# A change to a kernel

A Trainium2 kernel in Tile for eight cores. Each change is traced through the code before it is run; then its result is given, and at the end why.

## The inputs

From the reference program:

~~~python
D_MODEL = 1024
BATCH = 1
SEQ = 512
DEPTH = 2
DEC_BATCH = 1
DEC_SEQ = 256
PAST_LEN = 128
GRID_W = 64
CHUNK = 128
A_WIDTH = D_MODEL // 2
A_GROUPS = 4
A_GROUP_DIM = A_WIDTH // A_GROUPS
NA_HEADS = 8
NA_HEAD_DIM = (D_MODEL - A_WIDTH) // NA_HEADS
NA_WIDTH = NA_HEADS * NA_HEAD_DIM
NA_KH_MAX = 8
NA_KW = 16
DIFF_HEADS = 8
DIFF_HEAD_DIM = D_MODEL // DIFF_HEADS // 2
DIFF_WIDTH = DIFF_HEADS * 2 * DIFF_HEAD_DIM
D_FF = 4 * D_MODEL
Q_BLOCK = 128
LN_EPS = 1e-5
DEEPNORM_ALPHA = (2 * DEPTH) ** 0.25
DEEPNORM_BETA = (8 * DEPTH) ** -0.25
kernel_name = "hybrid_gmlp_natten_diffattn_encoder"
_first_inputs = setup_float32
_narrow_inputs = setup_float32
~~~

The reference program's inputs, by name, type and shape, before any split over the cores:

~~~text
x_prompt: bfloat16 [1, 512, 1024]
x_sample: bfloat16 [1, 256, 1024]
l0_w_in: bfloat16 [1024, 2560]
l0_w_out: bfloat16 [1024, 1024]
l0_gate_ln_g: bfloat16 [512]
l0_gate_ln_b: bfloat16 [512]
l0_w_spatial: bfloat16 [4, 128, 128]
l0_b_spatial: bfloat16 [4, 128]
l0_na_rpb: bfloat16 [8, 15, 31]
l0_ln1_g: bfloat16 [1024]
l0_ln1_b: bfloat16 [1024]
l0_w_ff1: bfloat16 [1024, 4096]
l0_w_ff2: bfloat16 [4096, 1024]
l0_ln2_g: bfloat16 [1024]
l0_ln2_b: bfloat16 [1024]
l1_w_in: bfloat16 [1024, 3072]
l1_w_out: bfloat16 [1024, 1024]
l1_lambda_q1: bfloat16 [64]
l1_lambda_k1: bfloat16 [64]
l1_lambda_q2: bfloat16 [64]
l1_lambda_k2: bfloat16 [64]
l1_subln_g: bfloat16 [128]
l1_ln1_g: bfloat16 [1024]
l1_ln1_b: bfloat16 [1024]
l1_w_ff1: bfloat16 [1024, 4096]
l1_w_ff2: bfloat16 [4096, 1024]
l1_ln2_g: bfloat16 [1024]
l1_ln2_b: bfloat16 [1024]
~~~

## The kernel

This version passes the check below. Parts that the changes do not touch are left out, as marked.

~~~python
import math
import ml_dtypes
import numpy as np
from concourse import bass, mybir
from concourse.kernels.custom_comms.operand import DstId, remote_transfer
from concourse.libnrt import PhysicalAddress, get_dma_mask_from_physical, logical_to_physical_core_id
BF = mybir.dt.bfloat16
F32 = mybir.dt.float32
ACT = mybir.ActivationFunctionType
ALU = mybir.AluOpType
AX = mybir.AxisListType
ALPHA = 4 ** 0.25
LAM_INIT = 0.8 - 0.6 * math.exp(-0.3)
EPS = 1e-5
BIG = 3.0e38
NEG = -1.0e9
GROUP = [list(range(8))]
def input_shard_spec():
    eight = ("core_a", "core_b", "hbm")
    return {
        "l0_w_ff1": (None, "hbm"),
        "l0_w_ff2": ("hbm", None),
# ... lines 23 to 29 left out
    }
def send(tc, cc, sem, peers):
    for arm in tc.SwitchCoreId([mybir.EngineType.Pool], n=256):
        me = arm.logical % 8
        todo = peers(me)
        if not todo:
            continue
        per = 16 // len(todo)
        taken, transfers = 0, []
        for rank, dst, src in todo:
            to = arm.logical - me + rank
            phys = logical_to_physical_core_id(to % 128, arm.node_id_4, trn_type="TRN2")
            pa = PhysicalAddress.from_phys(phys)
            free = get_dma_mask_from_physical(arm.pa.phys, phys) & ~taken
            lanes = sum(1 << e for e in [e for e in range(16) if free >> e & 1][:per])
            taken |= lanes
            transfers.append(
                remote_transfer(
                    dst_ids=[DstId(rid=pa.rid, pnc=pa.pnc)],
                    dma_engine_mask=lanes,
                    remote_sem=sem.sem,
                    src=src,
                    dst=dst,
                )
            )
        cc.remote_dma_fused(transfers)
def lanes_of(me, peer):
    return bin(get_dma_mask_from_physical(
        logical_to_physical_core_id(me, 0, trn_type="TRN2"),
        logical_to_physical_core_id(peer, 0, trn_type="TRN2"),
    )).count("1")
def kernel(tc, ins, outs):
    nc = tc.nc
    with tc.sbuf_pool(name="sb", bufs=1) as sb, tc.psum_pool(name="ps", bufs=1) as ps, tc.tile_pool(
        name="dr", bufs=1, space=bass.MemoryType.DRAM
    ) as dr:
        body(tc, nc, sb, ps, dr, ins, outs)
def body(tc, nc, sb, ps, dr, ins, outs):
    E = mybir.EngineType
    with tc.manual_schedule(engines={E.PE, E.Activation, E.DVE, E.Pool, E.SP}):
        Kernel(tc, nc, sb, ps, dr, ins, outs).run()
def after(tc, later, earlier):
    tc.add_manual_dep(
        later.ins,
        earlier.ins.name,
        mybir.DependencyInfo(mybir.DependencyClass.Sync, mybir.DependencyReason.DATA),
        reason="load order",
    )
class Kernel:
    def __init__(self, tc, nc, sb, ps, dr, ins, outs):
        self.tc, self.nc, self.sb, self.ps, self.dr, self.ins, self.outs = tc, nc, sb, ps, dr, ins, outs
        self.pe, self.dve, self.act, self.pool, self.sp = nc.tensor, nc.vector, nc.scalar, nc.gpsimd, nc.sync
        self.bulk = []
    def T(self, shape, dt, name, tag=None, bufs=None):
        kw = {}
        if tag:
            kw["tag"] = tag
        if bufs:
            kw["bufs"] = bufs
        return self.sb.tile(shape, dt, name=name, **kw)
    def bank(self, shape, dt, name):
        return self.ps.tile(shape, dt, name=name, tag="bank", bufs=8)
    def sem(self):
        return self.sems.pop(0)
    def load_bulk(self, out, in_, gate=None, depth=3):
        d = self.sp.dma_start(out=out, in_=in_)
        if gate is not None:
            after(self.tc, d, gate)
        if len(self.bulk) >= depth:
            after(self.tc, d, self.bulk[-depth])
        self.bulk.append(d)
    def wout_chunks(self, l):
        w = self.T([128, 8, 1024], BF, f"wo{l}", tag="wo")
        src = self.ins[f"l{l}_w_out"]
        chunks = []
        for q in range(8):
            if l == 0:
                h, c = q // 4, q % 4
                chunks.append(
                    (
                        w[64 * h : 64 * h + 64, 2 * c : 2 * c + 2],
                        src[512 * h + 128 * c : 512 * h + 128 * c + 128].rearrange("(r p) f -> p r f", p=64),
                    )
                )
            else:
                chunks.append((w[:, q], src[128 * q : 128 * q + 128]))
        return w, chunks
    def w1_chunks(self, l):
        w1, chunks = [], []
        for q in range(8):
            t = self.T([128, 8, 256], BF, f"w1_{l}_{q}", tag=f"w1_{q}")
            for h in range(2):
                src = self.ins[f"l{l}_w_ff1"][512 * h : 512 * h + 512, 256 * q : 256 * q + 256]
                chunks.append((t[:, 4 * h : 4 * h + 4], src.rearrange("(k p) c -> p k c", p=128)))
            w1.append(t)
        return w1, chunks
    def w2_chunks(self, l):
        w2, chunks = [], []
        for q in range(4):
            t = self.T([128, 16, 256], BF, f"w2_{l}_{q}", tag=f"w2_{q}")
            for h in range(4):
                src = self.ins[f"l{l}_w_ff2"][512 * h : 512 * h + 512, 256 * q : 256 * q + 256]
                chunks.append((t[:, 4 * h : 4 * h + 4], src.rearrange("(k p) c -> p k c", p=128)))
            w2.append(t)
        return w2, chunks
    def load_all(self, chunks, gate=None):
        for out, in_ in chunks:
            self.load_bulk(out, in_, gate)
            gate = None
    def warm(self, n):
        pt = self.bank([128, 128], F32, "warm")
        for _ in range(n):
            self.pe.matmul(pt[:], self.ones[:], self.ones[:], start=True, stop=True)
    def stats_mm(self, ysq):
        stat = self.bank([128, 2, 48], F32, "op_stat")
        for m in range(8):
            self.pe.matmul(stat[:], self.ones[:], ysq[:, m], start=(m == 0), stop=(m == 7))
        return stat
    def layer_norm(self, ysq, stat, gain, bias, out):
        dve, act, T = self.dve, self.act, self.T
        mean = stat[:, 0, :]
        m2 = T([128, 48], F32, "ln_m2", bufs=2)
        act.activation(m2[:], mean, ACT.Square)
        d = T([128, 8, 48], BF, "ln_d", bufs=2)
        sl = [slice(0, 4), slice(4, 8)]
        wide = lambda a: a.unsqueeze(1).to_broadcast([128, 4, 48])
        var = T([128, 48], F32, "ln_var", bufs=2)
        dve.scalar_tensor_tensor(var[:], stat[:, 1, :], EPS, m2[:], op0=ALU.add, op1=ALU.subtract)
        lnv = T([128, 48], F32, "ln_lnv", bufs=2)
        act.activation(lnv[:], var[:], ACT.Ln)
        rstd = T([128, 48], BF, "ln_rstd", bufs=2)
        act.activation(rstd[:], lnv[:], ACT.Exp, scale=-0.5)
        for j in sl:
            dve.tensor_tensor(d[:, j], ysq[:, j, 0], wide(mean), op=ALU.subtract)
        for j in sl:
            dve.tensor_tensor(d[:, j], d[:, j], wide(rstd[:]), op=ALU.mult)
            dve.tensor_tensor(d[:, j], d[:, j], gain[:, j], op=ALU.mult)
            dve.tensor_tensor(out[:, j], d[:, j], bias[:, j], op=ALU.add)
    def square(self, ysq, q):
        sl = slice(4 * q, 4 * q + 4)
        if q:
            self.dve.tensor_tensor(ysq[:, sl, 1], ysq[:, sl, 0], ysq[:, sl, 0], op=ALU.mult)
        else:
            self.act.activation(ysq[:, sl, 1], ysq[:, sl, 0], ACT.Square)
    def spread(self, lnc, l):
        out = []
        for v in range(4):
            t = self.T([128, 8, 48], BF, f"ln_w{l}_{v}", tag=f"ln_w{v}")
            c = 32 * l + 8 * v
            self.pool.tensor_copy(t[:], lnc[:, c : c + 8].unsqueeze(2).to_broadcast([128, 8, 48]))
            out.append(t)
        return out
    def out_proj_ln(self, l, rc, wo, xres, cols):
        tc, cc, dve = self.tc, self.cc, self.dve
        def proj(h, q):
            pt = self.bank([128, 4, 48], F32, "op_ps")
            for m in range(4):
                mm = 4 * q + m
                for r in range(8):
                    self.pe.matmul(
                        pt[:, m], wo[:, r, 128 * mm : 128 * mm + 128], rc[:, r, 48 * h : 48 * h + 48], start=(r == 0), stop=(r == 7)
                    )
            return pt
        def evac(h, q, pt):
            sl = slice(4 * q, 4 * q + 4)
            dve.scalar_tensor_tensor(ysq[h][:, sl, 0], xres[h][:, sl], ALPHA, pt[:], op0=ALU.mult, op1=ALU.add)
            self.square(ysq[h], q)
        def norm(h, stat):
            xp = self.x1p[l][h]
            self.layer_norm(ysq[h], stat, cols[0], cols[1], xp[:, 0])
            s = self.sem()
            send(tc, cc, s, lambda me: [(me ^ 1, xp[:, 1], xp[:, 0])])
            cc.wait_inc(s, 16, acquire=[xp[:, 1]])
        ysq = [self.T([128, 8, 2, 48], BF, "op_ysq", bufs=2) for h in range(2)]
        p = proj(0, 0)
        evac(0, 0, p)
        evac(0, 1, proj(0, 1))
        p = proj(1, 0)
        stat = self.stats_mm(ysq[0])
        p1 = proj(1, 1)
        norm(0, stat)
        self.warm(14)
        def second():
            evac(1, 0, p)
            evac(1, 1, p1)
            norm(1, self.stats_mm(ysq[1]))
        return second
    def ffn(self, l, w1, w2, cols, dst, second, each, late, started=None, between=None):
        tc, cc, pe, act, dve, T = self.tc, self.cc, self.pe, self.act, self.dve, self.T
        hid = T([128, 16, 2, 2, 48], BF, f"h{l}", tag="h")
        def up(h, sides, q, n):
            xp = self.x1p[l][h]
            m = len(sides)
            pt = self.bank([128, n, m, 48], F32, "f1_ps")
            for k0 in (0, 4):
                for b in range(n):
                    bb = n * q + b
                    for k in range(k0, k0 + 4):
                        i = pe.matmul(
                            pt[:, b],
                            w1[bb // 2][:, k, 128 * (bb % 2) : 128 * (bb % 2) + 128],
                            xp[:, sides[0] : sides[0] + m, k, :],
                            start=(k == 0 and b == 0),
                            stop=(k == 7),
                            skip_group_check=True,
                        )
            return i, pt
        def act2(h, sides, q, n, pt):
            m = len(sides)
            r = T([128, n, m, 48], F32, "f1_r", bufs=3)
            act.activation(r[:], pt[:], ACT.Relu)
            dve.tensor_tensor(hid[:, n * q : n * q + n, sides[0] : sides[0] + m, h, :], r[:], r[:], op=ALU.mult)
        i, pt = up(0, (0,), 0, 8)
        second()
        if started:
            started(i)
        act2(0, (0,), 0, 8, pt)
        act2(0, (0,), 1, 8, up(0, (0,), 1, 8)[1])
        for q in range(2):
            act2(0, (1,), q, 8, up(0, (1,), q, 8)[1])
        for q in range(4):
            act2(1, (0, 1), q, 4, up(1, (0, 1), q, 4)[1])
        def down(q, side, h0, nh, late=16, pt=None, blocks=(0, 1, 2, 3)):
            if pt is None:
                pt = self.bank([128, 4, nh, 48], F32, "f2_ps")
            for k0, k1 in ((0, late), (late, 16)):
                for b in blocks:
                    w = w2[2 * q + b // 2]
                    for k in range(k0, k1):
                        pe.matmul(
                            pt[:, b],
                            w[:, k, 128 * (b % 2) : 128 * (b % 2) + 128],
                            hid[:, k, side, h0 : h0 + nh, :],
                            start=(k == 0 and b == 0),
                            stop=(k == 15),
                            skip_group_check=True,
                        )
            return pt
        def partner(q):
            pt = down(q, 1, 0, 2, 12)
            part = T([128, 4, 2, 48], BF, "f2_part", bufs=2)
            act.copy(part[:], pt[:])
            s = self.sem()
            rcv = self.prt[l][q]
            send(tc, cc, s, lambda me: [(me ^ 1, rcv[:], part[:])])
            cc.wait_inc(s, 16, acquire=[rcv[:]])
        def resid(h, q):
            t = T([128, 4, 48], F32, "f2_t", bufs=4)
            dve.scalar_tensor_tensor(
                t[:], self.x1p[l][h][:, 0, 4 * q : 4 * q + 4], ALPHA, self.prt[l][q][:, :, h, :], op0=ALU.mult, op1=ALU.add
            )
            return t
        def total(h, q, pt, t):
            sl = slice(4 * q, 4 * q + 4)
            dve.tensor_tensor(ysq[h][:, sl, 0], t[:], pt[:, :, 0, :], op=ALU.add)
            self.square(ysq[h], q)
        def norm(h, stat):
            self.layer_norm(ysq[h], stat, cols[2], cols[3], dst[h][:])
        if between:
            between()
        ysq = [T([128, 8, 2, 48], BF, "op_ysq", bufs=2) for h in range(2)]
        partner(0)
        partner(1)
        p0 = down(0, 0, 0, 1)
        t = [[None, None], [None, None]]
        t[0][0] = resid(0, 0)
        total(0, 0, p0, t[0][0])
        p1 = down(1, 0, 0, 1)
        for h, q in ((0, 1), (1, 0), (1, 1)):
            t[h][q] = resid(h, q)
        total(0, 1, p1, t[0][1])
        p0 = down(0, 0, 1, 1, blocks=(0, 1))
        stat = self.stats_mm(ysq[0])
        p0 = down(0, 0, 1, 1, pt=p0, blocks=(2, 3))
        p1 = down(1, 0, 1, 1)
        norm(0, stat)
        if not late:
            each(0)
        total(1, 0, p0, t[1][0])
        total(1, 1, p1, t[1][1])
        if late:
            each(0)
        stat = self.stats_mm(ysq[1])
        norm(1, stat)
        each(1)
    def turn(self, src_tok, seq):
        if seq == 0:
            self.mT = self.T([128, 8, 2, 48], BF, "mT", bufs=2)
        n, t0, f0, f = ((4, 0, 0, 32), (2, 4, 32, 16))[seq]
        pt = self.bank([128, n, 128], BF, "mt_ps")
        for i in range(n):
            self.pe.transpose(pt[:, i], src_tok[:, t0 + i], self.ident[:])
        src = pt[:].rearrange("p i x -> p (i x)").rearrange("p (s h f) -> p s h f", s=8, h=2)
        eng = self.act.copy if seq == 0 else self.dve.tensor_copy
        return eng(self.mT[:, :, :, f0 : f0 + f], src)
    def to_owner(self, rc):
        cc = self.cc
        s = self.sem()
        n = cc.remote_dma_broadcast_einops(
            rc[:], self.mT[:].rearrange("p s h f -> p s (h f)"), remote_sem=s, rearrange="R p S f -> S p R f"
        )
        cc.wait_inc(s, n, acquire=[rc[:]])
    def scores(self, lhsT, kT, c0, nk):
        pS = self.bank([128, 512], F32, "s_ps")
        self.pe.matmul(pS[:, 0:nk], lhsT, kT[:, c0 : c0 + nk], start=True, stop=True)
        return pS
    def biased(self, pS, nk, table):
        z = self.T([128, 512], F32, "z", tag="xn", bufs=6)
        nm = self.T([128, 1], F32, "nm", bufs=8)
        self.dve.tensor_tensor_reduce(
            z[:, 0:nk], pS[:, 0:nk], table, scale=1.0, scalar=BIG, op0=ALU.add, op1=ALU.min, accum_out=nm[:]
        )
        return z, nm
    def soft(self, znm, nk, tag, su):
        z, nm = znm
        P = self.T([128, 512], BF, "P" + tag, bufs=3)
        self.act.activation(P[:, 0:nk], z[:, 0:nk], ACT.Exp, scale=-1.0, bias=nm[:], accum_out=su)
        return P
    def run(self):
        tc, nc, ins, outs, T, bank = self.tc, self.nc, self.ins, self.outs, self.T, self.bank
        pe, dve, act, pool, sp = self.pe, self.dve, self.act, self.pool, self.sp
        st_all = T([128, 8, 12], F32, "st_all")
        rc0 = T([128, 8, 96], BF, "rc0")
        rc1 = T([128, 8, 96], BF, "rc1")
        self.x1p = x1p = [[T([128, 2, 8, 48], BF, f"x1p{l}_{h}") for h in range(2)] for l in range(2)]
        self.prt = prt = [[T([128, 4, 2, 48], BF, f"prt{l}_{q}") for q in range(2)] for l in range(2)]
        fin = T([128, 8, 1024], BF, "fin")
        xT1 = fin[:, 0:6, :].rearrange("p a b -> p (a b)").rearrange("p (h j r k t) -> p h j r k t", h=2, j=2, r=8, k=4)
        xn = []
        def load_x(i):
            t = T([128, 1024], BF, f"xn{i}", tag="xn", bufs=6)
            src = ins["x_prompt"][0, 128 * i : 128 * i + 128] if i < 4 else ins["x_sample"][0, 128 * (i - 4) : 128 * (i - 4) + 128]
            sp.dma_start(out=t[:], in_=src)
            xn.append(t)
        win0 = T([128, 8, 5, 64], BF, "win0", tag="h")
        self.ones = ones = T([128, 128], BF, "ones")
        dve.memset(ones[:], 1.0 / 1024.0)
# ... lines 367 to 372 left out
        rdram = self.dr.tile([1, 672], BF, name="rdram")
# ... lines 374 to 376 left out
        act.preload_act_table_set("gelu_apprx_tanh_and_others")
        pid = sp.partition_id()
        def load_win0(slot, j):
            sp.dma_start(
                out=win0[:, :, slot, :],
                in_=ins["l0_w_in"][:, bass.ds(pid * 64 + 512 * j, 64)].rearrange("(k p) c -> p k c", p=128),
            )
# ... lines 384 to 409 left out
        sp.dma_start(out=wsp[:], in_=ins["l0_w_spatial"][0])
        bsp = T([128, 1], BF, "bsp")
        sp.dma_start(out=bsp[:], in_=ins["l0_b_spatial"][0].unsqueeze(1))
        glg = T([128, 64], BF, "glg")
        sp.dma_start(out=glg[:], in_=ins["l0_gate_ln_g"][:].partition_broadcast(128))
        glb = T([128, 64], BF, "glb")
        sp.dma_start(out=glb[:], in_=ins["l0_gate_ln_b"][:].partition_broadcast(128))
        small = []
        lnr = T([64, 128], BF, "lnr")
# ... lines 419 to 422 left out
        lamv = []
        for nm in ("q1", "k1", "q2", "k2"):
            t = T([128, 64], BF, f"lam{nm}")
            small.append((t[:], ins[f"l1_lambda_{nm}"][:].partition_broadcast(128)))
# ... lines 427 to 431 left out
        small.append((slope[:], slope_d[bass.ds(pid, 1), :].broadcast_to([128, 1])))
        epst = T([128, 1], F32, "epst")
        pool.memset(epst[:], EPS)
        b40 = T([128, 1], F32, "b40")
        pool.memset(b40[:], -20.0 * math.log(2.0))
        q0 = T([128, 768], BF, "q0", tag="q0")
        k0 = T([128, 768], BF, "k0", tag="k0")
        cm = tc.collective(
            replica_groups=GROUP,
            shared_outs=[st_all[:], rc0[:], rc1[:], fin[:]] + [t[:] for l in prt for t in l] + [t[:] for l in x1p for t in l],
            sems=28,
        )
        with cm as cc:
            self.cc = cc
            self.sems = list(cc.sems)
            sem = self.sem
            xT = T([128, 8, 768], BF, "xT", tag="xT")
            vu = T([128, 6, 128], F32, "vu")
            V0 = T([128, 6, 64], BF, "V0")
            def flip(i):
                c = slice(128 * i, 128 * i + 128)
                for h in range(2):
                    pt = bank([128, 4, 128], BF, "xt_ps")
                    for k in range(4):
                        kk = 4 * h + k
                        pe.transpose(pt[:, k], xn[i][:, 128 * kk : 128 * kk + 128], ident[:])
                    if h == 0:
                        act.copy(xT[:, 0:4, c], pt[:])
                    else:
                        dve.tensor_copy(xT[:, 4:8, c], pt[:])
            def proj(p):
                pv = bank([128, 2, 192], F32, "v_ps")
                for i in range(2):
                    c = slice(256 * p + 128 * i, 256 * p + 128 * i + 128)
                    for k in range(8):
                        pe.matmul(pv[:, i], xT[:, k, c], win0[:, k, 0:3, :], start=(k == 0), stop=(k == 7))
                act.activation(vu[:, 2 * p : 2 * p + 2], pv[:, :, 0:128], ACT.Gelu_apprx_tanh)
                dve.tensor_copy(V0[:, 2 * p : 2 * p + 2], pv[:, :, 128:192])
            def qk(c0, n):
                half = n // 2
                pq = []
                for j in range(2):
                    p = bank([128, 256], F32, "qk_ps")
                    c = slice(c0 + half * j, c0 + half * j + half)
                    for k in range(8):
                        pe.matmul(p[:, 0:half], win0[:, k, 3:5, :], xT[:, k, c], start=(k == 0), stop=(k == 7))
                    pq.append((p, c))
                return pq
            def qk_copy(c0, n, pq):
                half = n // 2
                for j in range(2):
                    p, c = pq[j]
                    if j == 0:
                        act.activation(q0[0:64, c], p[0:64, 0:half], ACT.Copy, scale=-0.125)
                    dve.tensor_copy(k0[0:64, c], p[64:128, 0:half])
                    if j == 1:
                        act.activation(q0[0:64, c], p[0:64, 0:half], ACT.Copy, scale=-0.125)
            st = T([128, 2, 6], F32, "st")
            vsq = T([128, 6, 64], F32, "vsq", tag="gs")
            def gate_stats(a, b):
                dve.tensor_reduce(st[:, 0, a:b], vu[:, a:b, 0:64], axis=AX.X, op=ALU.add)
                dve.tensor_tensor(vsq[:, a:b], vu[:, a:b, 0:64], vu[:, a:b, 0:64], op=ALU.mult)
                dve.tensor_reduce(st[:, 1, a:b], vsq[:, a:b], axis=AX.X, op=ALU.add)
            def share_stats():
                sg_ = sem()
                n = cc.remote_dma_broadcast_einops(
                    st_all[:], st[:].rearrange("p a b -> p (a b)"), remote_sem=sg_, repeat="R p f -> S p R f"
                )
                cc.wait_inc(sg_, n, acquire=[st_all[:]])
            flip(0)
            flip(1)
# ... lines 503 to 530 left out
            def tile_of(i):
                seq = 0 if i < 4 else 1
                c0, nk, kt0 = (0, 512, 0) if seq == 0 else (512, 256, 4)
                return i - 4 * seq, c0, nk, kt0, nk // 128
            S, P, PT = {}, {}, {}
            def na_b(i):
                a, c0, nk, kt0, nb = tile_of(i)
                S[i] = bank([128, 512], F32, "s_ps")
                pe.matmul(S[i][:, 0:nk], revt[:], wrev[:, 7 - 2 * a : 7 - 2 * a + nk // 64], start=True, stop=False)
            def na_s(i):
                a, c0, nk, kt0, nb = tile_of(i)
                if i not in S:
                    na_b(i)
                pe.matmul(S[i][:, 0:nk], q0[0:64, 128 * i : 128 * i + 128], k0[0:64, c0 : c0 + nk], start=False, stop=True)
            def na_bias(i):
                a, c0, nk, kt0, nb = tile_of(i)
                nm = T([128, 1], F32, "nm", bufs=8)
                dve.tensor_reduce(nm[:], S[i][:, 0:nk], axis=AX.X, op=ALU.min)
                S[i] = S[i], nm
            def na_soft(i):
                a, c0, nk, kt0, nb = tile_of(i)
                P[i] = self.soft(S[i], nk, "a", su0[:, i : i + 1])
# ... lines 553 to 556 left out
            def gate_pre():
                pool.tensor_copy(bsf[:], bsp[:])
                b2 = T([128, 64], F32, "g_b2")
                pool.tensor_scalar(b2[:], glb[:], rows[:], bsf[:], op0=ALU.mult, op1=ALU.add)
                u = vu[:, :, 64:128]
                pool.tensor_tensor(ub[:], u, b2[:].unsqueeze(1).to_broadcast([128, 6, 64]), op=ALU.mult)
                pool.tensor_tensor(up[:], u, glg[:].unsqueeze(1).to_broadcast([128, 6, 64]), op=ALU.mult)
# ... lines 564 to 579 left out
            def gate_mix():
                pm = bank([128, 6, 64], F32, "mix_ps")
                pe.matmul(pm[:], wsT[:], vl[:], start=True, stop=True)
                dve.tensor_tensor(up[:], up[:], pm[:], op=ALU.mult)
                dve.tensor_tensor(mtok[:, :, 0:64], up[:], ub[:], op=ALU.add)
            def na_flip1(i):
                a, c0, nk, kt0, nb = tile_of(i)
                S[i] = pt = bank([128, 4, 128], BF, "pt_ps")
                for b in range(nb):
                    pe.transpose(pt[:, b], P[i][:, 128 * b : 128 * b + 128], ident[:])
            def na_flip2(i):
                a, c0, nk, kt0, nb = tile_of(i)
                PT[i] = T([128, 4, 128], BF, "PT", bufs=2)
                (dve.tensor_copy if i == 4 else act.copy)(PT[i][:, 0:nb], S[i][:, 0:nb])
            def na_out1(i):
                a, c0, nk, kt0, nb = tile_of(i)
                P[i] = po = bank([128, 64], F32, "o_ps")
                for b in range(nb):
                    pe.matmul(po[:], PT[i][:, b], V0[:, kt0 + b], start=(b == 0), stop=(b == nb - 1))
            def na_out2(i):
                rs = T([128, 1], F32, "rs", bufs=4)
                dve.reciprocal(rs[:], su0[:, i : i + 1])
                dve.tensor_scalar(mtok[:, i, 64:128], P[i][:], rs[:], None, op0=ALU.mult)
# ... lines 603 to 620 left out
            for t in range(8):
# ... lines 622 to 641 left out
                if t == 7:
                    self.turn(mtok, 0)
            last = self.turn(mtok, 1)
            self.to_owner(rc0)
            self.load_all(w1_0c[8:] + w2_0c[:6], last)
            plc = bank([128, 64], BF, "lnc_ps")
            pe.transpose(plc[:], lnr[:], ident[0:64, 0:64])
            lnc = T([128, 64], BF, "lnc")
            act.copy(lnc[:], plc[:])
            cols0 = self.spread(lnc, 0)
            self.warm(14)
            second = self.out_proj_ln(0, rc0, wo0, [xown[:, h] for h in range(2)], cols0)
            win1 = T([128, 8, 3, 128], BF, "win1", tag="xT")
            win1_c = []
            for j in range(3):
                for h in range(2):
                    src = ins["l1_w_in"][512 * h : 512 * h + 512, bass.ds(pid * 128 + 1024 * j, 128)]
                    win1_c.append((win1[:, 4 * h : 4 * h + 4, j, :], src.rearrange("(k p) c -> p k c", p=128)))
            dist = T([128, 896], F32, "dist", tag="scr")
            pool.iota(dist[:], pattern=[[1, 896]], base=-384, channel_multiplier=-1, allow_small_or_imprecise_dtypes=True)
            q1 = T([128, 768], BF, "q1", tag="q0")
            x2 = [T([128, 8, 48], BF, f"x2_{h}") for h in range(2)]
            def gather(h, j):
                s = sem()
                n = cc.remote_dma_broadcast_einops(
                    xT1[:, h, j].rearrange("p r k t -> p r (k t)"),
                    x2[h][:, 4 * j : 4 * j + 4].rearrange("p k t -> p (k t)"),
                    remote_sem=s,
                    repeat="R p f -> S p R f",
                )
                cc.wait_inc(s, n, acquire=[xT1[:, h, j]])
            W = {}
            def started0(i):
                self.load_all(w2_0c[6:] + win1_c, i)
            def between0():
                W["w1"], c = self.w1_chunks(1)
                self.load_all(c[:4])
                W["rest"] = c[4:]
                constants()
            def constants():
                sgf = T([128, 128], F32, "sgf")
                pool.tensor_scalar(sgf[:], sg[:], 1.0 - LAM_INIT, None, op0=ALU.mult)
                W["alibi"] = alibi = T([128, 896], F32, "alibi", tag="tab")
                act.activation(alibi[:], dist[:], ACT.Abs, scale=slope[:])
                e = []
                for j in range(2):
                    prod = T([128, 64], F32, f"lprod{j}")
                    ls = T([128, 1], F32, f"ls{j}")
                    dve.tensor_tensor(prod[:], lamv[2 * j][:], lamv[2 * j + 1][:], op=ALU.mult)
                    dve.tensor_reduce(ls[:], prod[:], axis=AX.X, op=ALU.add)
                    le = T([128, 1], F32, f"le{j}")
                    act.activation(le[:], ls[:], ACT.Exp)
                    e.append(le)
                nlam = T([128, 1], F32, "nlam")
                dve.scalar_tensor_tensor(nlam[:], e[1][:], -LAM_INIT, e[0][:], op0=ALU.add, op1=ALU.subtract)
                lident = T([128, 128], F32, "lident")
                pool.tensor_scalar(lident[:], ident[:], nlam[:], None, op0=ALU.mult)
                W["sgf"], W["nlam"], W["lident"] = sgf, nlam, lident
            self.ffn(0, w1_0, w2_0, cols0, x2, second, lambda h: [gather(h, j) for j in range(2)], False, started=started0, between=between0)
            w1_1, alibi, sgf, nlam, lident = W["w1"], W["alibi"], W["sgf"], W["nlam"], W["lident"]
            k1 = T([128, 768], BF, "k1", tag="k0")
            vT1 = T([128, 768], BF, "vT1", tag="PTv")
            V1 = T([128, 6, 128], BF, "V1")
            for h in range(2):
                pq = bank([128, 8, 48], F32, "q1_ps")
                pk = bank([128, 8, 48], F32, "k1_ps")
                pv = bank([128, 8, 48], F32, "v1_ps")
                for k in range(8):
                    f, l = k == 0, k == 7
                    x = xT1[:, h, k // 4, :, k % 4, :]
                    last = pe.matmul(pq[:], win1[:, k, 0], x, start=f, stop=l)
                    if h == 0 and k == 5:
                        w2_1, w2_1c = self.w2_chunks(1)
                        wo1, wo1_c = self.wout_chunks(1)
                        self.load_all(W["rest"] + wo1_c + w2_1c[:1], last)
                    pe.matmul(pk[:], win1[:, k, 1], x, start=f, stop=l)
                    pe.matmul(pv[:], win1[:, k, 2], x, start=f, stop=l)
                for c0, n, f0 in ((0, 512, 0), (512, 256, 32)):
                    f = n // 16
                    def nat(t):
                        return t[:, c0 : c0 + n].rearrange("p (r h t) -> p r h t", r=8, h=2)[:, :, h, :]
                    act.activation(nat(q1), pq[:, :, f0 : f0 + f], ACT.Copy, scale=-0.125)
                    dve.tensor_copy(nat(k1), pk[:, :, f0 : f0 + f])
                for c0, n, f0 in ((0, 512, 0), (512, 256, 32)):
                    f = n // 16
                    act.copy(nat(vT1), pv[:, :, f0 : f0 + f])
            W["vt"] = vt = bank([128, 6, 128], BF, "vt_ps")
            def turn_v():
                for b in range(6):
                    pe.transpose(vt[:, b], vT1[:, 128 * b : 128 * b + 128], ident[:])
                dve.tensor_copy(V1[:], vt[:])
            dtok = T([128, 6, 128], BF, "dtok", tag="mtok")
            su1 = T([128, 2, 6], F32, "su1")
            ssq = T([128, 6], F32, "ssq")
            S, P, PT, O = {}, {}, {}, {}
            def da_s(i):
                a, c0, nk, kt0, nb = tile_of(i)
                S[i] = [self.scores(q1[64 * n : 64 * n + 64, 128 * i : 128 * i + 128], k1[64 * n : 64 * n + 64], c0, nk) for n in range(2)]
            def da_bias(i):
                a, c0, nk, kt0, nb = tile_of(i)
                tab = alibi[:, 384 - 128 * a : 384 - 128 * a + nk]
                S[i] = [self.biased(S[i][n], nk, tab) for n in range(2)]
            def da_soft(i):
                a, c0, nk, kt0, nb = tile_of(i)
                P[i] = [self.soft(S[i][n], nk, "ab"[n], su1[:, n, i : i + 1]) for n in range(2)]
            D, R = {}, {}
            epsu = T([128, 6], F32, "epsu")
            def da_mix(i):
                D[i] = T([128, 128], BF, "D", bufs=3)
                r = T([128, 1], F32, "recip", bufs=4)
                dve.reciprocal(r[:], su1[:, 1, i : i + 1])
                if i < 4:
                    ratio = T([128, 1], F32, "ratio", bufs=4)
                    pool.tensor_scalar(ratio[:], su1[:, 0, i : i + 1], r[:], nlam[:], op0=ALU.mult, op1=ALU.mult)
                    pool.tensor_scalar(D[i][:], ident[:], ratio[:], None, op0=ALU.mult)
                else:
                    dve.tensor_scalar(D[i][:], lident[:], su1[:, 0, i : i + 1], r[:], op0=ALU.mult, op1=ALU.mult)
                pool.tensor_scalar(epsu[:, i : i + 1], su1[:, 0, i : i + 1], su1[:, 0, i : i + 1], EPS * 2.0 ** -40, op0=ALU.mult, op1=ALU.mult)
            def da_flip1(i):
                a, c0, nk, kt0, nb = tile_of(i)
                S[i] = pt = bank([128, 4, 128], F32, "dpt_ps")
                for b in range(nb):
                    pe.matmul(pt[:, b], P[i][0][:, 128 * b : 128 * b + 128], ident[:], start=True, stop=False)
                    pe.matmul(pt[:, b], P[i][1][:, 128 * b : 128 * b + 128], D[i][:], start=False, stop=True)
            def da_flip2(i):
                a, c0, nk, kt0, nb = tile_of(i)
                PT[i] = T([128, 4, 128], BF, "PT", bufs=2)
                (act.copy if i in (1, 3) else dve.tensor_copy)(PT[i][:, 0:nb], S[i][:, 0:nb])
            def da_out1(i):
                a, c0, nk, kt0, nb = tile_of(i)
                O[i] = po = bank([128, 128], F32, "do_ps")
                for b in range(nb):
                    pe.matmul(po[:], PT[i][:, b], V1[:, kt0 + b], start=(b == 0), stop=(b == nb - 1))
            def da_sq(i):
                junk = T([128, 128], BF, "junk", bufs=1)
                act.activation(junk[:], O[i][:], ACT.Square, accum_out=ssq[:, i : i + 1])
            def da_rms(a, b):
                n = b - a
                ar = T([128, 4], F32, "ar", bufs=2)
                dve.scalar_tensor_tensor(ar[:, 0:n], ssq[:, a:b], 2.0 ** -47, epsu[:, a:b], op0=ALU.mult, op1=ALU.add)
                lr = T([128, 4], F32, "lr", bufs=2)
                act.activation(lr[:, 0:n], ar[:, 0:n], ACT.Ln)
                rr = T([128, 4], F32, "rr", bufs=2)
                act.activation(rr[:, 0:n], lr[:, 0:n], ACT.Exp, scale=-0.5, bias=b40[:])
                for i in range(n):
                    D[a + i] = rr[:, i : i + 1]
            def da_norm(i):
                dve.scalar_tensor_tensor(dtok[:, i], O[i][:], D[i], sgf[:], op0=ALU.mult, op1=ALU.mult)
            da_s(0)
            da_s(1)
            da_bias(0)
            for t in range(9):
                if 0 <= t - 1 < 6:
                    da_mix(t - 1)
                if 0 <= t - 3 < 6:
                    da_out1(t - 3)
                if t + 2 < 6:
                    da_s(t + 2)
                if 0 <= t - 1 < 6:
                    da_flip1(t - 1)
                if t + 1 < 6:
                    da_bias(t + 1)
                if t == 0:
                    turn_v()
                if t < 6:
                    da_soft(t)
                if 0 <= t - 2 < 6:
                    da_flip2(t - 2)
                for i in {4: (0,), 5: (1,), 6: (2, 3), 7: (4,), 8: (5,)}.get(t, ()):
                    da_sq(i)
                if t == 7:
                    da_rms(0, 4)
                    self.warm(4)
                if t == 8:
                    da_norm(0)
                    da_norm(1)
# ... lines 818 to 821 left out
                    self.turn(dtok, 0)
            last = self.turn(dtok, 1)
            self.to_owner(rc1)
            self.load_all(w2_1c[1:], last)
            self.warm(24)
            cols1 = self.spread(lnc, 1)
            second = self.out_proj_ln(1, rc1, wo1, x2, cols1)
            xo = [T([128, 8, 48], BF, f"xo{h}") for h in range(2)]
            total = sum(min(16, lanes_of(me, 0)) for me in range(1, 8))
            y0 = outs[0][0].rearrange("(c h t) f -> t c h f", h=2, t=32)
            y1 = outs[1][0].rearrange("(c h t) f -> t c h f", h=2, t=16)
            def finish(h, j):
                row = 64 * h
                pt = bank([48, 4, 128], BF, "fin_ps")
                for m in range(4):
                    pe.transpose(pt[:, m], xo[h][:, 4 * j + m], ident[:])
                c = slice(512 * j, 512 * j + 512)
                (act.copy if j or h == 0 else dve.tensor_copy)(fin[row : row + 48, 0, c], pt[:])
                s = sem()
                send(tc, cc, s, lambda me: [] if me == 0 else [(0, fin[row : row + 48, me, c], fin[row : row + 48, 0, c])])
                for arm in tc.SwitchCoreId([mybir.EngineType.Pool], n=256):
                    if arm.logical % 8 == 0:
                        cc.wait_inc(s, total, acquire=[fin[row : row + 48, 1:8, c]])
                if h == 0 and j == 0:
                    return
                if h == 0:
                    c = slice(0, 1024)
                with tc.If(pid == 0):
                    sp.dma_start(out=y0[:, :, h, c], in_=fin[row : row + 32, :, c])
                    sp.dma_start(out=y1[:, :, h, c], in_=fin[row + 32 : row + 48, :, c])
            self.ffn(1, w1_1, w2_1, cols1, xo, second, lambda h: [finish(h, j) for j in range(2)], True)
~~~

## The check

Each version is built for the chip and then run in the instruction-level simulator with its race detector on. The run must end, and the outputs must be finite and agree with the reference within bounds. A version can fail by a data race, a semaphore race, a deadlock, NaN or inf, wrong values, a read of memory that it has not written, or a refusal by the build. The simulator fills memory that was never written with NaN and refuses most reads of bytes that still belong to an earlier tile. Tile gives a tile its slot at its first write; tiles of one tag take their slots in the order in which the code first writes them, while other ready work may be reordered; a deadlock over slots is found when the kernel is built.

## Change 1, to the kernel above

~~~diff
--- before.py
+++ after.py
@@ -140,9 +140,10 @@
         pt = self.bank([128, 128], F32, "warm")
         for _ in range(n):
             self.pe.matmul(pt[:], self.ones[:], self.ones[:], start=True, stop=True)
-    def stats_mm(self, ysq):
-        stat = self.bank([128, 2, 48], F32, "op_stat")
-        for m in range(8):
+    def stats_mm(self, ysq, m0=0, m1=8, stat=None):
+        if stat is None:
+            stat = self.bank([128, 2, 48], F32, "op_stat")
+        for m in range(m0, m1):
             self.pe.matmul(stat[:], self.ones[:], ysq[:, m], start=(m == 0), stop=(m == 7))
         return stat
     def layer_norm(self, ysq, stat, gain, bias, out):
@@ -165,12 +166,12 @@
             dve.tensor_tensor(d[:, j], d[:, j], wide(rstd[:]), op=ALU.mult)
             dve.tensor_tensor(d[:, j], d[:, j], gain[:, j], op=ALU.mult)
             dve.tensor_tensor(out[:, j], d[:, j], bias[:, j], op=ALU.add)
-    def square(self, ysq, q):
-        sl = slice(4 * q, 4 * q + 4)
-        if q:
+    def square(self, ysq, m0, m1):
+        sl = slice(m0, m1)
+        if m0 == 0:
+            self.act.activation(ysq[:, sl, 1], ysq[:, sl, 0], ACT.Square)
+        else:
             self.dve.tensor_tensor(ysq[:, sl, 1], ysq[:, sl, 0], ysq[:, sl, 0], op=ALU.mult)
-        else:
-            self.act.activation(ysq[:, sl, 1], ysq[:, sl, 0], ACT.Square)
     def spread(self, lnc, l):
         out = []
         for v in range(4):
@@ -181,19 +182,22 @@
         return out
     def out_proj_ln(self, l, rc, wo, xres, cols):
         tc, cc, dve = self.tc, self.cc, self.dve
-        def proj(h, q):
-            pt = self.bank([128, 4, 48], F32, "op_ps")
-            for m in range(4):
-                mm = 4 * q + m
+        def proj(h, m0, m1, pt=None):
+            if pt is None:
+                pt = self.bank([128, 4, 48], F32, "op_ps")
+            for m in range(m0, m1):
                 for r in range(8):
                     self.pe.matmul(
-                        pt[:, m], wo[:, r, 128 * mm : 128 * mm + 128], rc[:, r, 48 * h : 48 * h + 48], start=(r == 0), stop=(r == 7)
+                        pt[:, m % 4], wo[:, r, 128 * m : 128 * m + 128], rc[:, r, 48 * h : 48 * h + 48], start=(r == 0), stop=(r == 7)
                     )
             return pt
-        def evac(h, q, pt):
-            sl = slice(4 * q, 4 * q + 4)
-            dve.scalar_tensor_tensor(ysq[h][:, sl, 0], xres[h][:, sl], ALPHA, pt[:], op0=ALU.mult, op1=ALU.add)
-            self.square(ysq[h], q)
+        def evac(h, m0, m1, pt):
+            sl = slice(m0, m1)
+            a = m0 % 4
+            dve.scalar_tensor_tensor(
+                ysq[h][:, sl, 0], xres[h][:, sl], ALPHA, pt[:, a : a + m1 - m0], op0=ALU.mult, op1=ALU.add
+            )
+            self.square(ysq[h], m0, m1)
         def norm(h, stat):
             xp = self.x1p[l][h]
             self.layer_norm(ysq[h], stat, cols[0], cols[1], xp[:, 0])
@@ -201,17 +205,20 @@
             send(tc, cc, s, lambda me: [(me ^ 1, xp[:, 1], xp[:, 0])])
             cc.wait_inc(s, 16, acquire=[xp[:, 1]])
         ysq = [self.T([128, 8, 2, 48], BF, "op_ysq", bufs=2) for h in range(2)]
-        p = proj(0, 0)
-        evac(0, 0, p)
-        evac(0, 1, proj(0, 1))
-        p = proj(1, 0)
-        stat = self.stats_mm(ysq[0])
-        p1 = proj(1, 1)
+        evac(0, 0, 4, proj(0, 0, 4))
+        evac(0, 4, 6, proj(0, 4, 6))
+        stat = self.stats_mm(ysq[0], 0, 4)
+        evac(0, 6, 8, proj(0, 6, 8))
+        self.stats_mm(ysq[0], 4, 6, stat)
+        p = proj(1, 0, 3)
+        self.stats_mm(ysq[0], 6, 8, stat)
+        proj(1, 3, 4, p)
+        p1 = proj(1, 4, 8)
         norm(0, stat)
         self.warm(14)
         def second():
-            evac(1, 0, p)
-            evac(1, 1, p1)
+            evac(1, 0, 4, p)
+            evac(1, 4, 8, p1)
             norm(1, self.stats_mm(ysq[1]))
         return second
     def ffn(self, l, w1, w2, cols, dst, second, each, late, started=None, between=None):
@@ -250,7 +257,8 @@
         for q in range(4):
             act2(1, (0, 1), q, 4, up(1, (0, 1), q, 4)[1])
         def down(q, side, h0, nh, late=16, pt=None, blocks=(0, 1, 2, 3)):
-            if pt is None:
+            fresh = pt is None
+            if fresh:
                 pt = self.bank([128, 4, nh, 48], F32, "f2_ps")
             for k0, k1 in ((0, late), (late, 16)):
                 for b in blocks:
@@ -260,7 +268,7 @@
                             pt[:, b],
                             w[:, k, 128 * (b % 2) : 128 * (b % 2) + 128],
                             hid[:, k, side, h0 : h0 + nh, :],
-                            start=(k == 0 and b == 0),
+                            start=(fresh and k == 0 and b == blocks[0]),
                             stop=(k == 15),
                             skip_group_check=True,
                         )
@@ -279,10 +287,11 @@
                 t[:], self.x1p[l][h][:, 0, 4 * q : 4 * q + 4], ALPHA, self.prt[l][q][:, :, h, :], op0=ALU.mult, op1=ALU.add
             )
             return t
-        def total(h, q, pt, t):
-            sl = slice(4 * q, 4 * q + 4)
-            dve.tensor_tensor(ysq[h][:, sl, 0], t[:], pt[:, :, 0, :], op=ALU.add)
-            self.square(ysq[h], q)
+        def total(h, m0, m1, pt, t):
+            sl = slice(m0, m1)
+            a = slice(m0 % 4, m0 % 4 + m1 - m0)
+            dve.tensor_tensor(ysq[h][:, sl, 0], t[:, a], pt[:, a, 0, :], op=ALU.add)
+            self.square(ysq[h], m0, m1)
         def norm(h, stat):
             self.layer_norm(ysq[h], stat, cols[2], cols[3], dst[h][:])
         if between:
@@ -291,25 +300,25 @@
         partner(0)
         partner(1)
         p0 = down(0, 0, 0, 1)
-        t = [[None, None], [None, None]]
-        t[0][0] = resid(0, 0)
-        total(0, 0, p0, t[0][0])
+        total(0, 0, 4, p0, resid(0, 0))
         p1 = down(1, 0, 0, 1)
-        for h, q in ((0, 1), (1, 0), (1, 1)):
-            t[h][q] = resid(h, q)
-        total(0, 1, p1, t[0][1])
+        t = [[None, resid(0, 1)], [resid(1, 0), resid(1, 1)]]
+        total(0, 4, 8, p1, t[0][1])
         p0 = down(0, 0, 1, 1, blocks=(0, 1))
         stat = self.stats_mm(ysq[0])
-        p0 = down(0, 0, 1, 1, pt=p0, blocks=(2, 3))
-        p1 = down(1, 0, 1, 1)
+        down(0, 0, 1, 1, pt=p0, blocks=(2, 3))
+        p1 = down(1, 0, 1, 1, blocks=(0, 1))
+        p2 = down(1, 0, 1, 1, blocks=(2, 3))
         norm(0, stat)
         if not late:
             each(0)
-        total(1, 0, p0, t[1][0])
-        total(1, 1, p1, t[1][1])
+        total(1, 0, 4, p0, t[1][0])
+        total(1, 4, 6, p1, t[1][1])
+        stat = self.stats_mm(ysq[1], 0, 6)
+        total(1, 6, 8, p2, t[1][1])
+        self.stats_mm(ysq[1], 6, 8, stat)
         if late:
             each(0)
-        stat = self.stats_mm(ysq[1])
         norm(1, stat)
         each(1)
     def turn(self, src_tok, seq):
@@ -353,8 +362,12 @@
         rc1 = T([128, 8, 96], BF, "rc1")
         self.x1p = x1p = [[T([128, 2, 8, 48], BF, f"x1p{l}_{h}") for h in range(2)] for l in range(2)]
         self.prt = prt = [[T([128, 4, 2, 48], BF, f"prt{l}_{q}") for q in range(2)] for l in range(2)]
-        fin = T([128, 8, 1024], BF, "fin")
-        xT1 = fin[:, 0:6, :].rearrange("p a b -> p (a b)").rearrange("p (h j r k t) -> p h j r k t", h=2, j=2, r=8, k=4)
+        fin = [T([128, 8, 512], BF, f"fin{j}") for j in range(2)]
+        xv = [
+            fin[j][:, 0:6, :].rearrange("p a b -> p (a b)").rearrange("p (h r k t) -> p h r k t", h=2, r=8, k=4) for j in range(2)
+        ]
+        def xT1(h, k):
+            return xv[k // 4][:, h, :, k % 4, :]
         xn = []
         def load_x(i):
             t = T([128, 1024], BF, f"xn{i}", tag="xn", bufs=6)
@@ -438,7 +451,7 @@
         k0 = T([128, 768], BF, "k0", tag="k0")
         cm = tc.collective(
             replica_groups=GROUP,
-            shared_outs=[st_all[:], rc0[:], rc1[:], fin[:]] + [t[:] for l in prt for t in l] + [t[:] for l in x1p for t in l],
+            shared_outs=[st_all[:], rc0[:], rc1[:]] + [t[:] for t in fin] + [t[:] for l in prt for t in l] + [t[:] for l in x1p for t in l],
             sems=28,
         )
         with cm as cc:
@@ -664,12 +677,12 @@
             def gather(h, j):
                 s = sem()
                 n = cc.remote_dma_broadcast_einops(
-                    xT1[:, h, j].rearrange("p r k t -> p r (k t)"),
+                    xv[j][:, h].rearrange("p r k t -> p r (k t)"),
                     x2[h][:, 4 * j : 4 * j + 4].rearrange("p k t -> p (k t)"),
                     remote_sem=s,
                     repeat="R p f -> S p R f",
                 )
-                cc.wait_inc(s, n, acquire=[xT1[:, h, j]])
+                cc.wait_inc(s, n, acquire=[xv[j][:, h]])
             W = {}
             def started0(i):
                 self.load_all(w2_0c[6:] + win1_c, i)
@@ -702,31 +715,39 @@
             k1 = T([128, 768], BF, "k1", tag="k0")
             vT1 = T([128, 768], BF, "vT1", tag="PTv")
             V1 = T([128, 6, 128], BF, "V1")
-            for h in range(2):
-                pq = bank([128, 8, 48], F32, "q1_ps")
-                pk = bank([128, 8, 48], F32, "k1_ps")
-                pv = bank([128, 8, 48], F32, "v1_ps")
-                for k in range(8):
-                    f, l = k == 0, k == 7
-                    x = xT1[:, h, k // 4, :, k % 4, :]
-                    last = pe.matmul(pq[:], win1[:, k, 0], x, start=f, stop=l)
-                    if h == 0 and k == 5:
-                        w2_1, w2_1c = self.w2_chunks(1)
-                        wo1, wo1_c = self.wout_chunks(1)
-                        self.load_all(W["rest"] + wo1_c + w2_1c[:1], last)
-                    pe.matmul(pk[:], win1[:, k, 1], x, start=f, stop=l)
-                    pe.matmul(pv[:], win1[:, k, 2], x, start=f, stop=l)
-                for c0, n, f0 in ((0, 512, 0), (512, 256, 32)):
+            pieces = ((0, 512, 0), (512, 256, 32))
+            def nat(t, h, c0, n):
+                return t[:, c0 : c0 + n].rearrange("p (r h t) -> p r h t", r=8, h=2)[:, :, h, :]
+            def qkv(pt, j, h, ks):
+                for k in ks:
+                    i = pe.matmul(pt[:], win1[:, k, j], xT1(h, k), start=(k == 0), stop=(k == 7))
+                return i
+            def qk_out(h, pq, pk):
+                for c0, n, f0 in pieces:
                     f = n // 16
-                    def nat(t):
-                        return t[:, c0 : c0 + n].rearrange("p (r h t) -> p r h t", r=8, h=2)[:, :, h, :]
-                    act.activation(nat(q1), pq[:, :, f0 : f0 + f], ACT.Copy, scale=-0.125)
-                    dve.tensor_copy(nat(k1), pk[:, :, f0 : f0 + f])
-                for c0, n, f0 in ((0, 512, 0), (512, 256, 32)):
-                    f = n // 16
-                    act.copy(nat(vT1), pv[:, :, f0 : f0 + f])
-            W["vt"] = vt = bank([128, 6, 128], BF, "vt_ps")
+                    act.activation(nat(q1, h, c0, n), pq[:, :, f0 : f0 + f], ACT.Copy, scale=-0.125)
+                    dve.tensor_copy(nat(k1, h, c0, n), pk[:, :, f0 : f0 + f])
+            def v_out(h, pv):
+                for c0, n, f0 in pieces:
+                    act.copy(nat(vT1, h, c0, n), pv[:, :, f0 : f0 + n // 16])
+            w2_1, w2_1c = self.w2_chunks(1)
+            wo1, wo1_c = self.wout_chunks(1)
+            pts = [bank([128, 8, 48], F32, f"{n}1_ps") for n in "qkv"]
+            for k in range(8):
+                for j in range(3):
+                    last = qkv(pts[j], j, 0, (k,))
+                if k == 5:
+                    self.load_all(W["rest"] + wo1_c + w2_1c[:1], last)
+            qk_out(0, pts[0], pts[1])
+            v_out(0, pts[2])
+            pts = [bank([128, 8, 48], F32, f"{n}1_ps") for n in "qkv"]
+            for k in range(8):
+                for j in range(2):
+                    qkv(pts[j], j, 1, (k,))
+            qk_out(1, pts[0], pts[1])
+            qkv(pts[2], 2, 1, range(4))
             def turn_v():
+                vt = bank([128, 6, 128], BF, "vt_ps")
                 for b in range(6):
                     pe.transpose(vt[:, b], vT1[:, 128 * b : 128 * b + 128], ident[:])
                 dve.tensor_copy(V1[:], vt[:])
@@ -788,6 +809,7 @@
             def da_norm(i):
                 dve.scalar_tensor_tensor(dtok[:, i], O[i][:], D[i], sgf[:], op0=ALU.mult, op1=ALU.mult)
             da_s(0)
+            qkv(pts[2], 2, 1, range(4, 8))
             da_s(1)
             da_bias(0)
             for t in range(9):
@@ -801,10 +823,11 @@
                     da_flip1(t - 1)
                 if t + 1 < 6:
                     da_bias(t + 1)
-                if t == 0:
-                    turn_v()
                 if t < 6:
                     da_soft(t)
+                if t == 0:
+                    v_out(1, pts[2])
+                    turn_v()
                 if 0 <= t - 2 < 6:
                     da_flip2(t - 2)
                 for i in {4: (0,), 5: (1,), 6: (2, 3), 7: (4,), 8: (5,)}.get(t, ()):
@@ -835,18 +858,15 @@
                 pt = bank([48, 4, 128], BF, "fin_ps")
                 for m in range(4):
                     pe.transpose(pt[:, m], xo[h][:, 4 * j + m], ident[:])
-                c = slice(512 * j, 512 * j + 512)
-                (act.copy if j or h == 0 else dve.tensor_copy)(fin[row : row + 48, 0, c], pt[:])
+                f = fin[j]
+                (act.copy if j or h == 0 else dve.tensor_copy)(f[row : row + 48, 0], pt[:])
                 s = sem()
-                send(tc, cc, s, lambda me: [] if me == 0 else [(0, fin[row : row + 48, me, c], fin[row : row + 48, 0, c])])
+                send(tc, cc, s, lambda me: [] if me == 0 else [(0, f[row : row + 48, me], f[row : row + 48, 0])])
                 for arm in tc.SwitchCoreId([mybir.EngineType.Pool], n=256):
                     if arm.logical % 8 == 0:
-                        cc.wait_inc(s, total, acquire=[fin[row : row + 48, 1:8, c]])
-                if h == 0 and j == 0:
-                    return
-                if h == 0:
-                    c = slice(0, 1024)
+                        cc.wait_inc(s, total, acquire=[f[row : row + 48, 1:8]])
+                c = slice(512 * j, 512 * j + 512)
                 with tc.If(pid == 0):
-                    sp.dma_start(out=y0[:, :, h, c], in_=fin[row : row + 32, :, c])
-                    sp.dma_start(out=y1[:, :, h, c], in_=fin[row + 32 : row + 48, :, c])
+                    sp.dma_start(out=y0[:, :, h, c], in_=f[row : row + 32])
+                    sp.dma_start(out=y1[:, :, h, c], in_=f[row + 32 : row + 48])
             self.ffn(1, w1_1, w2_1, cols1, xo, second, lambda h: [finish(h, j) for j in range(2)], True)
~~~

### Trace

1. Hunks in order.
 - `stats_mm` takes `m0, m1, stat`: bank `op_stat`.
 - `square` takes `m0, m1`.
 - `proj`/`evac` work on ranges of `op_ps` and `ysq`; the `out_proj_ln` sequence is split.
 - `down` uses `fresh` and `blocks[0]` for `start`: bank `f2_ps`.
 - `total` takes ranges; the ffn tail gains a bank `p2` and a split `stat`.
 - `fin` becomes two `[128, 8, 512]` tiles; `xT1` becomes a function over `xv`; `shared_outs` and `gather` follow.
 - The qkv block is recut, with half of one v group moved past `da_s(0)`. `vt` is created inside `turn_v`, which moves after `da_soft(0)`.
 - `finish` stores each `j` separately.

2. `proj` and `evac` indices. `proj(0, 0, 4)` writes `pt[:, 0..3]`, and `evac(0, 0, 4)` has a = 0 and reads four columns. `proj(0, 4, 6)` writes `pt[:, m % 4]` = 0, 1; `evac` reads `pt[:, 0:2]`. `proj(0, 6, 8)` passes no `pt`, so it takes a new tile and writes columns 2, 3; a = 2 gives `pt[:, 2:4]`. Does any evac read an unwritten column? No: each range equals the written one. For h = 1, `proj(1, 0, 3)` fills 0..2, `proj(1, 3, 4, p)` fills 3, and `p1` fills 0..3 before `second()` reads them. Each m group runs start at r = 0 to stop at r = 7 before the next opens, so a later `start` in that bank clears bits of finished groups only; the Trainium skill's PSUM page says `first_mm` clears bits and leaves data.

3. The split statistic. Order on PE: stats m = 0..3 (start at m = 0), `proj(0, 6, 8)`, stats 4, 5, `proj(1, 0, 3)`, stats 6, 7 (stop at 7). Could an intervening `start=True` wipe the open sum? The projections write other `bank` tiles of their own, each a full PSUM bank, and the cleared region is only the bank holding the output. The sum survives. The writers of `ysq[:, m]`: `evac(0, 0, 4)` before m 0..3, `evac(0, 4, 6)` before 4, 5, `evac(0, 6, 8)` before 6, 7, both planes (plane 1 by `square`: ACT when m0 = 0, DVE otherwise).

4. Bank slots there. First writes: op_ps A, B, stat C, op_ps D, p E, p1 F, warm G, `up` tile H: eight. The next, the stat in `second()`, needs A, released by `evac(0, 0, 4)`, which no later PE work blocks. C is released by `norm(0, stat)`, whose DVE and ACT work precedes `second()`. Earlier tiles before A are the `mt_ps`, `lnc_ps` and warm tiles, all read by instructions already issued. No cycle.

5. `down`. `start=(fresh and k == 0 and b == blocks[0])`. Call `p0` with blocks (0, 1): start at b = 0, k = 0; b = 1, k = 0 finds its bits clear and overwrites. The continuation with `pt=p0, blocks=(2, 3)`: `fresh` is False, no start; columns 2, 3 still have clear bits from the first start, because their columns were never written since. `p1` blocks (0, 1): normal. `p2` blocks (2, 3): fresh, start at b = 2, b = 3 overwrites. With the old `b == 0` test `p2` would have had no start; the new test supplies it. `partner` with late = 12: second pass has k from 12, so no second start.

6. `total`. `total(1, 4, 6, p1, t[1][1])`: a = slice(0, 2), columns written by `p1`. `total(1, 6, 8, p2, ...)`: a = slice(2, 4), columns written by `p2`. `t[:, a]` is [128, 2, 48] and `pt[:, a, 0, :]` is the same. `f2_t` has bufs = 4 and still four tiles, in the order (0,0), (0,1), (1,0), (1,1). Statistics: m 0..5 after `total(1, 4, 6)`, m 6, 7 after `total(1, 6, 8)`; `norm(1, stat)` uses the tile returned by the first call, and the second adds into it. In the late case `each(0)` falls between with two `fin_ps` banks; live then are stat and those two. No shortage.

7. `fin` and `xv`. `fin[j][:, 0:6, :]` is 6 × 512 = 3072 elements; h·r·k·t = 2·8·4·48 = 3072. `gather(h, j)` writes `xv[j][:, h]` as [p, 8, 192] from `x2[h][:, 4j:4j+4]`, 192 elements. `xT1(h, k)` reads `xv[k // 4][:, h, :, k % 4, :]`, [p, 8, 48], the chunk k of x2. The names agree. Total bytes: 2 × 8 KiB against 16 KiB, equal; both tiles are in `shared_outs`.

8. The qkv block. h = 0: `pts` q, k, v each k = 0..7, start at 0, stop at 7; the gate `last` is defined at k = 5, and `w2_1c`, `wo1_c` exist before it. h = 1: q, k complete, `qk_out(1, ...)` writes the other half of q1 and k1; `da_s(0)` therefore reads full tensors. v runs k 0..3, then `da_s(0)` writes two `s_ps` banks, then v k 4..7 without start. Is the partial v harmed? Same argument as step 3: distinct banks. `v_out(1, pts[2])` is after the last v matmul, before `turn_v`; `vT1` h = 0 came from `v_out(0, ...)`. V1 is first read by `da_out1(0)` at t = 3, after `turn_v` at t = 0.

9. Deadlock there? PE: da_s(0), v 4..7, da_s(1), da_s(2), transposes of vT1. ACT: qk_out, v_out(0), qk_out(1), da_soft(0), v_out(1). DVE: k1 copies, da_bias(0), da_bias(1), V1 copy. The transposes wait for v_out(1), which waits for da_soft(0), which waits for da_bias(0), which waits for da_s(0), earlier on PE. Slots counting from q(h0) = 0: v(h1) 5, s 6..11, vt 12, then da_s(3) is 13, 14. 8 to 12 can reuse q, k, v of h0 and q, k of h1; for 13 and 14, s 6 and s 7 are freed by da_bias(0), and v(h1) by v_out(1) at t = 0. All releasers come earlier. `W["vt"]` disappears; no printed line reads it.

10. Final stores. A remote core writes core 0's `fin[j][row:row+48, me]`, overlapping bytes that core 0's PE read as xT1, now including the late v k 4..7. Is that read ordered? It feeds vT1, V1, da_out1, dtok, mT, then core 0's `to_owner(rc1)`, which every sender waits for before its own out projection and `finish`. Ordered.

11. `finish` per j: local slot 0 copied, `wait_inc` acquires `f[row:row+48, 1:8]` with the same `total`, then the store reads `f[row:row+32]`, [32, 8, 512], against `y0[:, :, h, c]` of [32, 8, 512]; the y1 pair is [16, 8, 512]. Each store follows its own j's wait. h = 1 uses partitions 64..111, apart from h = 0's stores. Semaphores taken: still one per `finish`. An `If` followed by another `send` already occurred for h = 1.

12. Weighing: no fault found. The riskiest new access is the v group left open across `da_s(0)`, closed by `start=(k == 0)` and its own bank; next the `p2` start, closed by `b == blocks[0]`. The forecast is that the version passes.

Verdict before the run: it passes the check (chance of passing: 88 in 100).

### Result

The version passed the check.

## Why change 1 passed

A near version read memory that it had not written, or went out of bounds:

~~~text
concourse.bass_interp.WorkerFailure: Worker process crashed during simulation: 3 (exit code 1), 4 (exit code 1)
Worker 3 raised RuntimeError: Attempt to read data for psum tensor f2_ps_2777 (id: 73) accessed memory that's potentially conflicting with
- f1_ps_1808 (line 91, id: 65)
~~~

From that version to this one:

~~~diff
--- before.py
+++ after.py
@@ -258,5 +258,6 @@
             act2(1, (0, 1), q, 4, up(1, (0, 1), q, 4)[1])
         def down(q, side, h0, nh, late=16, pt=None, blocks=(0, 1, 2, 3)):
-            if pt is None:
+            fresh = pt is None
+            if fresh:
                 pt = self.bank([128, 4, nh, 48], F32, "f2_ps")
             for k0, k1 in ((0, late), (late, 16)):
@@ -268,5 +269,5 @@
                             w[:, k, 128 * (b % 2) : 128 * (b % 2) + 128],
                             hid[:, k, side, h0 : h0 + nh, :],
-                            start=(k == 0 and b == 0),
+                            start=(fresh and k == 0 and b == blocks[0]),
                             stop=(k == 15),
                             skip_group_check=True,
~~~

The easiest place to break is the new bank of `p2 = down(1, 0, 1, 1, blocks=(2, 3))`. It never runs block 0, so it opens its accumulation only through `start=(fresh and k == 0 and b == blocks[0])`.

The near version kept `start=(k == 0 and b == 0)`, which is false for every matmul of that call. By the Trainium skill's PSUM page, a matmul without the first flag adds wherever a written bit is set. The bits left by the bank's earlier tile therefore turn the first matmuls into reads of old data. The message says the same: a read for `f2_ps_2777` met memory of `f1_ps_1808`. It names no instruction, but the two versions give a different start flag to only one matmul in each layer, the first of `p2`, so that bank is the one read.

The count fits. After the last `f1_ps` come two `partner` banks, `p0`, `p1`, the second `p0`, `stat`, the second `p1`, and `p2` is eighth, with `bufs=8`, if slots rotate.

`fresh` keeps the other case as it was: the continuation `pt=p0, blocks=(2, 3)` carries no start. Columns 2 and 3 there find bits cleared by the bank's first start and overwrite. A second start there would clear only the bits of blocks 0 and 1, whose sums are finished, and would leave their data. In the earlier passing kernel the old test was enough, because every new bank began at block 0. The near version was not run on a chip.

The trace in hindsight. The forecast was right. Step 5 decided it: "With the old `b == 0` test `p2` would have had no start", which is the near version's fault.

Step 4 is false in part. "Earlier tiles before A are the mt_ps, lnc_ps and warm tiles, all read by instructions already issued": `warm` tiles are written and read by nothing, and at layer 1 the eight tiles before A also include `do_ps`, with no `lnc_ps` among them. At layer 0 some of those tiles lie in left-out lines. Nothing fails from it.

The pass settles, for the simulator, the open v group across `da_s(0)`, the split statistic, the slot order and the per-`j` stores.

To carry over. When an accumulation is split so that a new PSUM bank begins at a block other than the first, check that the first matmul into that bank carries the start flag and that a continuation does not carry it while another sum in that bank is unfinished.
